# Hybrid mixer blocks, a state-space block and an expert layer

A Trainium2 kernel in Tile, and a series of changes to it. Each change is traced through the code, then its result is given.

The kernel keeps 16 meta positions and 256 tokens channel-major in `X` and runs `block1` layers, a block with a state-space scan and short convolution, and a routed expert layer. `proj` loads weights through rings of tiles, splits them into high and low parts, and sums three matmuls per step in PSUM banks from `pp` ("mm", 4 slots) or `pb` ("big", 4 slots). In the state-space part `dt_chain` builds the running decay sum `Ar` and its key-side transpose `Ak`, `cb_chain` builds the masked products `CB`, `ssd_decay` turns differences of `Ar` into weights `e`, and `ssd_chain` multiplies them with `xdt` into `Y`. The scalar engine does the table functions and high-part copies, the vector engine the elementwise work, and generators interleave the chains with projections. The framework derives the waits between conflicting accesses to a tile from the order in which they are written, and `tc.high_priority` alters only scheduling priority.

## The kernel

This version passes the check below. Parts that the changes do not touch are left out, as marked.

~~~python
from contextlib import ExitStack
import concourse.bass as bass
import concourse.tile as tile
from concourse import mybir
from concourse._compat import with_exitstack
F32 = mybir.dt.float32
F32R = mybir.dt.float32r
I32 = mybir.dt.int32
BF16 = mybir.dt.bfloat16
AF = mybir.ActivationFunctionType
ALU = mybir.AluOpType
AX = mybir.AxisListType
PSUM = bass.MemoryType.PSUM
T = 256
NM = 16
TT2 = T + NM
D = 1024
KD = 8
EPS = 1e-6
BIG = 1e30
AHEAD = 1000
URGENT = 3000
FIRST = 1000000
ROOT_AT = 1
def dram(ap, offset, dims):
    return bass.AP(tensor=ap.tensor, offset=ap.offset + offset, ap=dims)
@with_exitstack
def tile_two_blocks(ctx: ExitStack, tc: tile.TileContext, I, out, dbg=None):
    nc = tc.nc
    V, S, G, PE = nc.vector, nc.scalar, nc.gpsimd, nc.tensor
    dbg = dbg or {}
    cp = ctx.enter_context(tc.tile_pool(name="cp", bufs=1))
    pp = ctx.enter_context(tc.tile_pool(name="pp", bufs=4, space=PSUM))
    pb = ctx.enter_context(tc.tile_pool(name="pb", bufs=4, space=PSUM))
    sp = ctx.enter_context(tc.tile_pool(name="sp", bufs=2))
    rings = {"raw": [], "whi": [], "wlo": []}
    def open_ring(stack, name, raw, split):
        pool = stack.enter_context(tc.tile_pool(name=name, bufs=1, reuse_waits="tile"))
        for tag, n in (("raw", raw), ("whi", split), ("wlo", split)):
            def take(cols_, dt, name=name + tag, n=n):
                return pool.tile([128, cols_], dt, name=name, bufs=n)
            rings[tag] += [take] * n
    def widen_ring(pool, name, n):
        def take(cols_, dt):
            return pool.tile([128, KD * TT2], dt, name=name, bufs=n)[:, :cols_]
        rings["raw"] += [take] * n
    def ring_tile(tag, cols_, dt):
        take = rings[tag].pop(0)
        rings[tag].append(take)
        return take(cols_, dt)
    def raw_tile():
        return ring_tile("raw", 2048, F32)
    def split_tiles():
        return ring_tile("whi", 1024, F32R), ring_tile("wlo", 1024, F32R)
    def bank():
        return pp.tile([128, 512], F32, name="mm")
    def cbank():
        return pb.tile([128, 512], F32, name="big")
    def long_sum():
        return [cbank().rearrange("p (m t) -> p m t", m=2) for _ in range(4)]
    def dump(name, ap):
        if name in dbg:
            nc.sync.dma_start(dbg[name], ap)
    X = cp.tile([128, KD, TT2], F32, name="X")
    open_ring(ctx, "ra", 3, 4)
    hp_ = ctx.enter_context(tc.tile_pool(name="hp", bufs=1, reuse_waits="tile"))
    hh, hl = (hp_.tile([128, KD * TT2], F32R, name=nm).rearrange("p (k t) -> p k t", k=KD) for nm in ("hh", "hl"))
    rw = ctx.enter_context(tc.tile_pool(name="rw", bufs=2, reuse_waits="tile"))
    def raw8(dt=F32, n=TT2):
        return rw.tile([128, KD * TT2], dt, name="rw")[:, :KD * n].rearrange("p (k t) -> p k t", k=KD)
    c1 = ExitStack()
    c1p = c1.enter_context(tc.tile_pool(name="c1p", bufs=1))
    ld_stack = ExitStack()
    ld = ld_stack.enter_context(tc.tile_pool(name="ld", bufs=2))
    with tc.tile_pool(name="ini", bufs=1) as ini:
        ji = ini.tile([128, 256], I32, name="ji")
        ident = cp.tile([128, 128], F32, name="ident")
# ... lines 78 to 80 left out
        quarter = cp.tile([128, 128], F32, name="quarter")
        V.memset(quarter, 0.25 / D)
        warm = cp.tile([128, 1], F32, name="warm")
        eps_c = cp.tile([128, 4], F32, name="eps_c")
# ... lines 85 to 89 left out
        rs = cp.tile([128, TT2], F32, name="rs")
        V.memset(rs[:, 0:NM], 1.0)
        hot = cp.tile([64, 32], F32R, name="hot")
        for b in (0, 32):
            V.tensor_copy(hot[b:b + 32], ident[b:b + 32, b:b + 32])
        rows2 = cp.tile([64, T], F32R, name="rows2")
        V.tensor_scalar(rows2, ji[0:64], 0.0, None, op0=ALU.mult)
        ge = ini.tile([128, 256], F32, name="ge")
        V.tensor_scalar(ge, ji, 0.0, None, op0=ALU.is_ge)
        mask_t = c1p.tile([128, 256], F32, name="mask_t")
        V.tensor_scalar(mask_t, ge, 0.5, 2 * BIG, op0=ALU.subtract, op1=ALU.mult)
        vis = []
        for qt in range(2):
            le = ini.tile([128, 256], F32, name=f"le{qt}")
            V.tensor_scalar(le, ji, 128.0 * qt, None, op0=ALU.is_le)
            vq = c1p.tile([128, 128 * (qt + 1)], F32, name=f"vis{qt}")
            V.tensor_scalar(vq, le[:, :128 * (qt + 1)], 1.0, BIG, op0=ALU.subtract, op1=ALU.mult)
            vis.append(vq)
        kT = c1p.tile([128, 4, T], F32, name="kT")
        kiT = c1p.tile([128, T], F32, name="kiT")
        vext = c1p.tile([128, 2, 4, 130], F32, name="vext")
        V.memset(vext[:, :, :, 128:130], 1.0)
    def mm3(o, wh, wl, xh, xl, start, stop, skip=False):
        PE.matmul(o, lhsT=wh, rhs=xh, start=start, stop=False, skip_group_check=skip)
        PE.matmul(o, lhsT=wh, rhs=xl, start=False, stop=False, skip_group_check=skip)
        PE.matmul(o, lhsT=wl, rhs=xh, start=False, stop=stop, skip_group_check=skip)
    def split(hi, lo, src):
        S.activation(hi, src, AF.Copy)
        V.tensor_tensor(lo, src, hi.bitcast(F32), op=ALU.subtract)
    def split_rows(hl_, src, n):
        S.activation(hl_[0:n], src, AF.Copy)
        V.tensor_tensor(hl_[32:32 + n], src, hl_[0:n].bitcast(F32), op=ALU.subtract)
    def wload(src, a, b, ahead=AHEAD):
        raw = raw_tile()
        v = raw[:, :a * b].rearrange("p (a b) -> p a b", a=a)
        with tc.high_priority(offset=ahead):
            nc.sync.dma_start(v, src)
        return v
    def wsplit(v, a, b, ahead=AHEAD):
        hi, lo = split_tiles()
        h = hi[:, :a * b].rearrange("p (a b) -> p a b", a=a)
        l = lo[:, :a * b].rearrange("p (a b) -> p a b", a=a)
        with tc.high_priority(offset=ahead):
            split(h, l, v)
        return h, l
    def cols(w, c0, n, r0=0, k=KD):
        return w[r0:r0 + 128 * k, c0:c0 + n].rearrange("(k p) c -> p k c", p=128)
    def normed(k, n0, n1):
        return hh[:, k, n0:n1], hl[:, k, n0:n1]
    def proj(w, c0, consume, n0=NM, n1=TT2, per_k=None, x=normed, bank=bank, ws=None):
        raw = None if ws else wload(cols(w, c0, 256), KD, 256)
        wide = n1 - n0 > T
        if wide:
            outs = [bank()[:, :n1 - n0] for _ in range(2)]
        else:
            ps = bank().rearrange("p (m t) -> p m t", m=2)[:, :, :n1 - n0]
            outs = [ps[:, 0], ps[:, 1]]
        ws = ws or {}
        def step(m, k):
            if m not in ws:
                ws[m] = wsplit(raw[:, :, 128 * m:128 * m + 128], KD, 128)
            mm3(outs[m], ws[m][0][:, k], ws[m][1][:, k], *x(k, n0, n1),
                k == 0 and (m == 0 or wide), k == KD - 1, skip=True)
        if per_k:
            for k in range(KD):
                for m in range(2):
                    step(m, k)
                per_k(k)
            for m in range(2 if wide else 0):
                consume(m, outs[m])
        else:
            for m in range(2):
                for k in range(KD):
                    step(m, k)
                if wide:
                    consume(m, outs[m])
        if not wide:
            consume(ps)
    def plain(k):
        pass
# ... lines 170 to 178 left out
    def proj_few(parts, n, n0, n1, x=normed):
        wh, wl = load_few(parts, n)
        ps = bank()[:, :n1 - n0]
        for k in range(KD):
            mm3(ps, wh[:, k], wl[:, k], *x(k, n0, n1), k == 0, k == KD - 1)
        return ps
# ... lines 185 to 216 left out
    later = []
    def flush(keep=0):
        while len(later) > keep:
            f, *a = later.pop(0)
            f(*a)
    def defer(*call):
        flush()
        later.append(call)
    def defer_more(*call):
        later.append(call)
    chains = []
    def tick(n=2):
        for c in chains[:n]:
            if next(c, "end") == "end":
                chains.remove(c)
    def finish(c):
        while c in chains:
            if next(c, "end") == "end":
                chains.remove(c)
    def warm_root(f=AF.Ln):
        tc.keep_in_program_order(S.activation(warm, eps_c[:, 2:3], f))
    def behind(instructions):
        s = ExitStack()
        for i in instructions:
            s.enter_context(tc.issue_after(i.ins))
        return s
    def square_sum(ps, lo=NM, hi=TT2, g=None, fast=True):
        n = hi - lo
        sums = []
        def step(k):
            if k % 2 == 0:
                sums.append(sp.tile([128, 2, T], F32, name="sq", bufs=2)[:, :, :n])
            if g is not None:
                S.activation(sums[-1][:, k % 2], X[:, k, lo:hi], AF.Square, scale=g[:, k:k + 1])
            elif k % 2:
                S.activation(sums[-1], X[:, k - 1:k + 1, lo:hi], AF.Square)
            if k % 2 and k > 1:
                V.tensor_tensor(sums[0], sums[0], sums.pop(), op=ALU.add)
        def total():
            for i in range(2):
                PE.matmul(ps, lhsT=quarter, rhs=sums[0][:, i], start=i == 0, stop=i == 1)
        return (urgent(step) if fast else step), total
    def at_step(n, f):
        return lambda k: f() if k == n else None
    def inv_root_cols(o, v, add=EPS / 4):
        q, z = (sp.tile([128, 2], F32, name=nm)[:, :v.shape[1]] for nm in ("cq", "cz"))
        S.activation(q, v, AF.Sqrt, bias=eps_c[:, 0:1])
        V.reciprocal(o, q)
        V.scalar_tensor_tensor(z, v, add, o, op0=ALU.add, op1=ALU.mult)
        V.tensor_tensor(z, z, q, op=ALU.add)
        V.reciprocal(o, z)
    def urgent(f):
        def g(*a, **k):
            with tc.high_priority(offset=URGENT):
                return f(*a, **k)
        return g
    def inv_root(o, v, add=EPS / 4, bias=0):
        n = v.shape[1]
        q = sp.tile([128, T], F32, name="rq", bufs=1)[:v.shape[0], :n]
        S.activation(q, v, AF.Ln, bias=eps_c[:v.shape[0], bias:bias + 1])
        S.activation(q, q, AF.Exp, scale=-0.5)
        V.scalar_tensor_tensor(o, v, add, q, op0=ALU.add, op1=ALU.mult)
        V.tensor_tensor(o, o, q, op=ALU.mult)
        V.tensor_scalar(o, o, -0.25, 0.75, op0=ALU.mult, op1=ALU.add)
        V.tensor_tensor(o, o, q, op=ALU.mult)
    def scale_split(g, lo=NM, hi=TT2, ks=range(KD)):
        for k in ks:
            hn = sp.tile([128, T], F32, name="hn", bufs=4)[:, :hi - lo]
            V.scalar_tensor_tensor(hn, X[:, k, lo:hi], g[:, k:k + 1], rs[:, lo:hi], op0=ALU.mult, op1=ALU.mult)
            split(hh[:, k, lo:hi], hl[:, k, lo:hi], hn)
    def scaling(g, k0, n=4, ahead=0):
        def step(k):
            if (k + 1) % (KD // n) == 0:
                with tc.high_priority(offset=ahead):
                    scale_split(g, ks=[k0 + k // (KD // n)])
        return step
    class RawSplit:
        def __init__(self, g, before=0):
            self.g, self.lo = g, NM - before
            self.h, self.l = (raw8(F32R, T + before) for _ in range(2))
            if before:
                for dst, src in ((self.h, hh), (self.l, hl)):
                    S.activation(dst[:, :, :before], src[:, :, self.lo:NM].bitcast(F32), AF.Copy)
        def of(self, k, n0=NM, n1=TT2):
            return tuple(r[:, k, n0 - self.lo:n1 - self.lo] for r in (self.h, self.l))
        def __call__(self, p):
            with tc.high_priority(offset=URGENT):
                for k in (2 * p, 2 * p + 1):
                    h, l = self.of(k)
                    g = self.g[:, k:k + 1]
                    last = [S.activation(h, X[:, k, NM:], AF.Copy, scale=g),
                            V.scalar_tensor_tensor(l, X[:, k, NM:], g, h.bitcast(F32), op0=ALU.mult, op1=ALU.subtract)]
            return last
    def conv(o, ps, w, b, taps, n):
        if b is None:
            S.activation(o, ps, AF.Copy, scale=w(taps - 1))
        else:
            S.activation(o, ps, AF.Identity, bias=b, scale=w(taps - 1))
        for j in range(1, taps):
            V.scalar_tensor_tensor(o[:, j:n], ps[:, :n - j], w(taps - 1 - j), o[:, j:n],
                                   op0=ALU.mult, op1=ALU.add)
# ... lines 318 to 328 left out
    def softplus(o, x, tmp):
        e, s, s2 = tmp
        V.tensor_scalar(e, x, -1.0, None, op0=ALU.mult)
        V.tensor_tensor(e, e, x, op=ALU.min)
        S.activation(e, e, AF.Exp)
        log1p_small(o, e, (s, s2))
        V.scalar_tensor_tensor(o, x, 0.0, o, op0=ALU.max, op1=ALU.add)
    def load_rows(name, parts, engs):
        n = sum(r for r, _ in parts)
        rows = sp.tile([128, 128], F32, name="prow")
# ... lines 339 to 342 left out
        def to_columns():
            ps = bank()[:, :n]
            PE.transpose(ps, rows[:n], ident[:n, :n])
            pc = cp.tile([128, n], F32, name=name)
# ... lines 347 to 353 left out
    def load_params(name, parts):
        return load_rows(name, parts, (G,))()
    def vec(ap):
        return ap.rearrange("(m p) -> m p", p=128)
    def mat(ap):
        return ap.rearrange("j (m p) -> (j m) p", p=128)
    with ld_stack:
        with tc.high_priority(offset=FIRST):
            to_columns = load_rows("pg0", [(8, vec(I["norm_mix"][0])), (1, I["inv_freq"])], (nc.sync, G))
        xtok = [ld.tile([128, D], F32, name="xtok") for _ in range(2)]
# ... lines 364 to 366 left out
        with tc.high_priority(offset=FIRST):
            pos_i = ld.tile([128, T], I32, name="pos_i")
# ... lines 369 to 373 left out
        with tc.high_priority(offset=FIRST):
            def angles():
                ang = ld.tile([128, T], F32, name="ang")
# ... lines 377 to 379 left out
                MAGIC = 12582912.0
                nrd = ld.tile([128, T], F32, name="nrd")
# ... lines 382 to 390 left out
            def sines(ang, nrd):
                cos = c1p.tile([128, T], F32, name="cos")
                sin = c1p.tile([128, T], F32, name="sin")
                S.activation(cos, nrd, AF.Sin)
                S.activation(sin, ang, AF.Sin)
                for b in (0, 64):
                    V.tensor_scalar(sin[b:b + 32], sin[b:b + 32], -1.0, None, op0=ALU.mult)
                return cos, sin
# ... lines 399 to 414 left out
        with behind(last):
            cos, sin = sines(*turned)
            meta = ld.tile([16, D], F32, name="meta")
# ... lines 418 to 423 left out
    def params1(l):
        Q = P1[l] = {}
# ... lines 426 to 434 left out
        ifb = Q["ifb"] = cp.tile([128, 8], F32, name=f"ifb{l}")
        G.dma_start(ifb[:, 0:4], dram(I["mlstm_i_bias"][l], 0, [[0, 128], [1, 4]]))
        G.dma_start(ifb[:, 4:8], dram(I["mlstm_f_bias"][l], 0, [[0, 128], [1, 4]]))
        for t_, nm in (("wa", "rglru_w_a"), ("wx", "rglru_w_x")):
            w_ = Q[t_] = b1.tile([128, 4, 128], F32, name=t_)
# ... lines 440 to 443 left out
        sm = b1.tile([128, 3, 4], F32, name="sm")
        splus = b1.tile([128, 4], F32, name="splus")
        nlam = b1.tile([128, 4], F32, name="nlam")
        V.tensor_scalar(nlam, Q["lam"], -1.0, None, op0=ALU.mult)
        softplus(splus, nlam, (sm[:, 0], sm[:, 1], sm[:, 2]))
        for nm, f in (("sc_n", -4.0), ("sc_p", 4.0)):
            Q[nm] = b1.tile([128, 4], F32, name=nm)
            V.tensor_scalar(Q[nm], splus, f, None, op0=ALU.mult)
    def block1(l):
        W = I["w_in"][l]
        g_mix = P1[l]["g_mix"] if l else g0
        cs_r = b1.tile([128, 2, T], F32, name="f2", bufs=6)
        def rope_into(dst, ps, c, s):
            n = ps.shape[1]
            sw = b1.tile([128, 2, T], F32, name="f2", bufs=6)[:, :n]
            for b in range(4):
                a = 32 * (b ^ 1)
                S.activation(sw[32 * b:32 * b + 32], ps[a:a + 32], AF.Copy)
            t1 = b1.tile([128, 2, T], F32, name="f2", bufs=6)[:, :n]
            V.tensor_tensor(t1, ps, c[:, None, :].to_broadcast([128, n, T]), op=ALU.mult)
            V.tensor_tensor(sw, sw, s[:, None, :].to_broadcast([128, n, T]), op=ALU.mult)
            V.tensor_tensor(dst, t1, sw, op=ALU.add)
        halves.clear()
        fours[:] = [f5] * 5 + [r4_] * 4
        qi = f4([128, 4, T])
        aq = f4([128, 4, T])
        warm_root()
        st = bank()[:, :T]
        held = []
        raw = raws["mix"].of
        def q_root():
            total()
            urgent(inv_root)(rs[:, NM:], st)
            for i, t in enumerate((cos, sin)):
                urgent(V.tensor_tensor)(cs_r[:, i], t, rs[:, NM:], op=ALU.mult)
        def rope_raw(dst):
            return lambda ps: rope_into(dst, ps, cs_r[:, 0], cs_r[:, 1])
        def q1_done(ps):
            urgent(rope_raw(qi[:, 0:2]))(held[0])
            rope_raw(qi[:, 2:4])(ps)
        with behind(last if l == 0 else ()):
            step, total = square_sum(st)
            proj(W, 4616, held.append, per_k=step, x=raw, ws=None if l else ws)
            proj(W, 4872, q1_done, per_k=at_step(ROOT_AT, q_root), x=raw)
        ps = proj_few([(W, 5128, 64)], 64, NM, TT2, raw)
        rope_raw(kiT[:, None, :])(ps[:, None, :])
        ps = proj_few([(W, 5192, 8), (W, 2048, 8)], 16, NM, TT2, raw)
        msb = b1.tile([16, T], F32, name="f1", bufs=4)
        V.tensor_tensor(msb, ps[0:16], rs[0:16, NM:], op=ALU.mult)
        proj(W, 3080, rope_raw(aq[:, 0:2]), per_k=scaling(g_mix, 0, 2), x=raw)
        if l == 0:
            params1(0)
        Q = P1[l]
        mcw, mcb, mnm, rcw, rcb, rba, rbx, g_ffn, fcw, fcb, ifb, wa, wx, sc_n, sc_p = (Q[n] for n in (
            "mcw", "mcb", "mnm", "rcw", "rcb", "rba", "rbx", "g_ffn", "fcw", "fcb", "ifb", "wa", "wx",
            "sc_n", "sc_p"))
        bias = []
        def index_chain():
            for qt in range(2):
                n = 128 * (qt + 1)
                acc = b1.tile([128, n], F32, name=f"acc{qt}")
                for hp in (0, 2):
                    for j in range(2):
                        hs = slice(64 * j, 64 * j + 64)
                        ps = cbank().rearrange("p (m t) -> p m t", m=2)[:, :, :n]
                        for i in range(2):
                            PE.matmul(ps[:, i], lhsT=qi[hs, hp + i, 128 * qt:128 * qt + 128], rhs=kiT[hs, :n],
                                      start=True, stop=True)
                        rl = b1.tile([128, 2, T], F32, name="f2", bufs=6)[:, :, :n]
                        S.activation(rl, ps, AF.Relu, scale=0.125)
                        for i in range(2):
                            h = 2 * (hp + i) + j
# ... lines 516 to 520 left out
                m8 = b1.tile([128, 8], F32, name="m8", bufs=2)
# ... lines 522 to 526 left out
                bq = b1.tile([128, n], F32, name=f"bias{qt}")
# ... lines 528 to 532 left out
        def attention_chain():
            for qt, h0, nh in ((0, 0, 8), (1, 0, 4), (1, 4, 4)):
# ... lines 535 to 551 left out
                nm = b1.tile([128, 8], F32, name="nm", bufs=2)[:, :nh]
                V.tensor_reduce(nm, s, axis=AX.X, op=ALU.max, negate=True)
                den = b1.tile([128, 8], F32, name="den", bufs=2)[:, :nh]
# ... lines 555 to 564 left out
                for q in range(2):
# ... lines 566 to 568 left out
                    pt = b1.tile([128, 512], F32, name="f2", bufs=6)
# ... lines 570 to 584 left out
        def gate_chain():
            g3 = b1.tile([128, 3, 2, 4], F32, name="g3")
# ... lines 587 to 597 left out
            lfi = b1.tile([4, 2, T], F32, name="f2", bufs=6)
# ... lines 599 to 614 left out
        def rglru_chain():
            for m in range(4):
# ... lines 617 to 620 left out
                tr = b1.tile([128, 2, T], F32, name="f2", bufs=6)
# ... lines 622 to 625 left out
                a2 = b1.tile([128, T], F32, name="f1", bufs=4)
# ... lines 627 to 638 left out
        def mlstm_chain():
            c_s = 0.25 * 128 ** -0.5
            mst = b1.tile([128, 2, 4, 4], F32, name="mst")
            num = f4([128, 2, 4, 128])
            for hp in range(2):
                Ps = []
                for j in range(2):
# ... lines 646 to 648 left out
                    e = b1.tile([128, 384], F32, name="f15", bufs=4)
# ... lines 650 to 660 left out
                for tt in range(2):
# ... lines 662 to 673 left out
                    for j in range(2):
                        h = 2 * hp + j
                        sqm = b1.tile([128, 128], F32, name="sqm", bufs=2)
# ... lines 677 to 696 left out
            for hp in range(2):
# ... lines 698 to 701 left out
                ya = b1.tile([128, 2, T], F32, name="f2", bufs=6)
# ... lines 703 to 706 left out
        w8 = b1.tile([128, 2, 8], F32, name="w8")
        gi = b1.tile([128, 2, 4], F32, name="gi")
        gf = b1.tile([128, 2, 4], F32, name="gf")
        lf = b1.tile([128, 2, 4], F32, name="lf")
        rows = b1.tile([4, 3, T], F32, name="rows")
        bm = b1.tile([128, 2, 8], F32, name="bm")
        em = b1.tile([128, 2, 4], F32, name="em")
# ... lines 714 to 738 left out
        yBh, yBl = (fp.tile([128, 4, T], F32R, name=nm, bufs=2) for nm in ("yh", "yl"))
        yCh, yCl = (fp.tile([128, 4, T], F32R, name=nm, bufs=2) for nm in ("yh", "yl"))
        def rx_done(c, ps):
            for j in range(2):
                m = 2 * c + j
                conv(xr[:, m], ps[:, j], lambda tap: rcw[:, 4 * tap + m:4 * tap + m + 1], rcb[:, m:m + 1], 4, T)
# ... lines 745 to 754 left out
        def mqk_done(c, ps):
            for j in range(2):
                m = 2 * c + j
                y = b1.tile([128, T], F32, name="f1", bufs=4)
                conv(y, ps[:, j], lambda tap: mcw[:, 8 * tap + m:8 * tap + m + 1], mcb[:, m:m + 1], 4, T)
                th = b1.tile([128, T], F32, name="f1", bufs=4)
# ... lines 761 to 770 left out
        def mo_done(c, ps):
            o = og[:, 2 * c:2 * c + 2]
            S.activation(o, ps, AF.Tanh, scale=0.5)
            for j in range(2):
                V.tensor_scalar(o[:, j], o[:, j], 1.0, mnm[:, 2 * c + j:2 * c + j + 1], op0=ALU.add, op1=ALU.mult)
# ... lines 776 to 783 left out
        for n, i in enumerate((1, 2, 0)):
# ... lines 785 to 789 left out
            if n == 1:
                yAh, yAl = (fp.tile([128, 4, T], F32R, name=nm, bufs=2) for nm in ("yh", "yl"))
            yh, yl = ((yAh, yAl), (yBh, yBl), (yCh, yCl))[i]
            for mp in range(4):
                mg = mgs[mp // 2][:, 2 * (mp % 2):2 * (mp % 2) + 2]
                th = b1.tile([128, 2, T], F32, name="f2", bufs=6)
# ... lines 796 to 810 left out
                if n == 2:
                    mh = b1.tile([128, 2, T], F32R, name="mh", bufs=2)
                    ml = b1.tile([128, 2, T], F32R, name="ml", bufs=2)
# ... lines 814 to 823 left out
        acc = long_sum()
        Wu = I["ffn_up"][l]
        held = []
        step, total = square_sum(st)
        def u_root():
            total()
            urgent(inv_root)(rs[:, NM:], st)
        def with_root(ps):
            h = b1.tile([128, 2, T], F32, name="f2", bufs=6)
            V.tensor_tensor(h, ps, rs[:, None, NM:].to_broadcast([128, 2, T]), op=ALU.mult)
            return h
        def g_done(f, pr, ps):
            for j in range(2):
                m = 2 * f + j
                conv(pr[:, j], ps[:, j], lambda tap: fcw[:, 24 * tap + m:24 * tap + m + 1], fcb[:, m:m + 1], 3, T)
            S.activation(pr, pr, AF.Gelu_apprx_tanh)
        def u_done(f, pr, ps):
            if f != 1:
                flush()
            V.tensor_tensor(pr, pr, ps, op=ALU.mult)
            mh = b1.tile([128, 2, T], F32R, name="mh", bufs=2)
            ml = b1.tile([128, 2, T], F32R, name="ml", bufs=2)
            split(mh, ml, pr)
            if f == 11:
                raws["mix"] = RawSplit(*((P1[1]["g_mix"],) if l == 0 else (g12, 2)))
            (defer if f != 1 else defer_more)(down_step, acc, cols(I["ffn_down"][l], 0, D, 256 * f, 2), f == 0, f == 11, mh, ml, raws["mix"])
        raw = raws["ffn"].of
        proj(Wu, 0, held.append, per_k=step, x=raw)
        proj(Wu, 3072, held.append, per_k=at_step(ROOT_AT, u_root), x=raw)
        for f in range(1, 12):
            pr = b1.tile([128, 2, T], F32, name="f2", bufs=6)
            def g1_done(ps):
                pr0 = b1.tile([128, 2, T], F32, name="f2", bufs=6)
                g_done(0, pr0, with_root(held[0]))
                u_done(0, pr0, with_root(held[1]))
                g_done(1, pr, with_root(ps))
            if f == 1:
                proj(Wu, 256, g1_done, per_k=scaling(g_ffn, 0), x=raw)
            else:
                proj(Wu, 256 * f, lambda ps: g_done(f, pr, ps))
            if f == 1:
                proj(Wu, 3072 + 256, lambda ps: u_done(f, pr, with_root(ps)), per_k=scaling(g_ffn, 4, ahead=300), x=raw)
            else:
                proj(Wu, 3072 + 256 * f, lambda ps: u_done(f, pr, ps))
            if l == 0 and f == 5:
                params1(1)
            if l == 1 and f == 5:
                late_params()
        flush()
        dump(f"x{l}", X)
    P2 = {}
    def late_params():
        j3 = b1.tile([128, 128], I32, name="f1", bufs=4)
# ... lines 877 to 897 left out
        ge = sp.tile([128, 2, 8], F32, name="ge")
# ... lines 899 to 902 left out
        V.tensor_scalar(g_f1e, g_f1e, 0.5, None, op0=ALU.mult)
        V.tensor_tensor(g12, P2["a"][0], P2["b"][0], op=ALU.mult)
        warm_root()
        ps = bank()[:, :NM]
# ... lines 907 to 913 left out
    prow2 = cp.tile([128, 2, 16], F32, name="prow2")
    Dcol = cp.tile([128, 8], F32, name="Dcol")
    g12 = cp.tile([128, 8], F32, name="g12")
    g_f1e = cp.tile([128, 8], F32, name="g_f1e")
    rbias = cp.tile([128, 20], F32, name="rbias")
    wr = cp.tile([128, KD, 20], F32, name="wr")
    before = cp.tile([128, 2, 128], BF16, name="before")
    down4 = cp.tile([128, 4], F32, name="down4")
    with c1:
        b1 = c1.enter_context(tc.tile_pool(name="b1", bufs=1, reuse_waits="tile"))
        fp = c1.enter_context(tc.tile_pool(name="fp", bufs=5, reuse_waits="tile"))
        def f5():
            return fp.tile([128, 4 * T], F32, name="f4")
        halves, fours = [], []
        def r4_():
            if not halves:
                w = raw8().rearrange("p k t -> p (k t)")
                halves.extend((w[:, :4 * T], w[:, 4 * TT2:4 * TT2 + 4 * T]))
            return halves.pop(0)
        def f4(shape):
            f = fours.pop(0)
            fours.append(f)
            return f().rearrange("p (a b c) -> p a b c", a=shape[1], b=shape[2]) if len(shape) == 4 else \
                f()[:, :shape[1] * shape[2]].rearrange("p (a b) -> p a b", a=shape[1])
# ... lines 938 to 943 left out
    bx = ctx.enter_context(tc.tile_pool(name="bx", bufs=1, reuse_waits="tile"))
    b2 = c2.enter_context(tc.tile_pool(name="b2", bufs=1, reuse_waits="tile"))
    W = I["w_in_2"][0]
    g_mix, scv, sbv, ssn, xcw, scn = P2["a"]
    g_f1, g_ffn = P2["b"]
    def roots():
        total()
        urgent(inv_root)(rs[:, NM:], st, EPS * EPS / 4, 1)
        tc.keep_in_program_order(S.activation(na, prow2[:, 1], AF.Exp))
    def residual():
        with tc.issue_after(z_ins[-1].ins):
            inv_root(s1, s1)
        for k in range(KD):
            V.scalar_tensor_tensor(X[:, k, NM:], X[:, k, NM:], g_f1[:, k:k + 1], s1, op0=ALU.mult, op1=ALU.mult)
        dump("xb1", X)
    warm_root()
    st = cbank()[:, :T]
    step, total = square_sum(st, g=g_f1e)
    na = b2.tile([128, 16], F32, name="na")
    s1 = b2.tile([128, T], F32, name="s1")
    Y = b2.tile([128, 16, T], F32, name="Y")
    dtp = b2.tile([128, 3, 16], F32, name="dtp")
    Ar = b2.tile([16, TT2], F32, name="Ar")
    Ak = b2.tile([128, 3, 16], F32, name="Ak")
    xdt = bx.tile([128, 3, D], F32, name="xdt")
    CB = b2.tile([128, 4, 416], F32, name="CB")
    tl = ((0, 128), (128, 256), (256, 272))
    def dt_chain(dts):
        ps = cbank()
        dt = b2.tile([128, 3, 16], F32, name="dt")
        V.memset(dt, 0.0)
# ... lines 975 to 979 left out
        d3 = b2.tile([128, 3, 3, 16], F32, name="d3")
        softplus(dtp, dt, (d3[:, 0], d3[:, 1], d3[:, 2]))
        dA = b2.tile([128, 3, 16], F32, name="dA")
        V.scalar_tensor_tensor(dA, dtp, -1.0, na[:, None, :].to_broadcast([128, 3, 16]), op0=ALU.mult, op1=ALU.mult)
        yield
        yield
        ps = cbank()[0:16, :TT2]
        for i, (a, b) in enumerate(tl):
            PE.transpose(ps[:, a:b], dA[:b - a, i], ident[:b - a, :b - a])
        V.tensor_tensor_scan(Ar, ps, zero[0:16].to_broadcast([16, TT2]), 0.0, op0=ALU.add, op1=ALU.add)
        split_rows(rows2, Ar[:, NM:], 16)
        yield
        ps = cbank()
        for i, (a, b) in enumerate(tl):
            PE.transpose(ps[:b - a, 16 * i:16 * i + 16], Ar[:, a:b], ident[:16, :16])
        V.tensor_copy(Ak[:, 0:2].rearrange("p a b -> p (a b)"), ps[:, 0:32])
        V.tensor_copy(Ak[0:16, 2], ps[0:16, 32:48])
        yield
    def cb_chain():
        yield
        for g in range(4):
            ps = cbank()
            PE.matmul(ps[:, 0:256], lhsT=B2[:, g, 0:128], rhs=C2_[:, g, 16:272], start=True, stop=True)
            PE.matmul(ps[:, 256:400], lhsT=B2[:, g, 128:256], rhs=C2_[:, g, 128:272], start=True, stop=True)
            PE.matmul(ps[0:16, 400:416], lhsT=B2[:, g, 256:272], rhs=C2_[:, g, 256:272], start=True, stop=True)
            V.tensor_tensor(CB[:, g, 0:400], ps[:, 0:400], m_a[:, 0:400], op=ALU.mult)
            V.tensor_tensor(CB[0:16, g, 400:416], ps[0:16, 400:416], m_a[0:16, 400:416], op=ALU.mult)
            if g % 2:
                yield
    def xdt_chain():
        for q in range(2):
            for i, (a, b) in enumerate(tl):
                ps = cbank()[:b - a]
                for m in range(4):
                    PE.transpose(ps[:, 128 * m:128 * m + 128], xs2[:, 4 * q + m, a:b], ident)
                V.tensor_tensor(xdt[:b - a, i, 512 * q:512 * q + 512].rearrange("p (h d) -> p h d", d=64),
                                ps.rearrange("p (h d) -> p h d", d=64),
                                dtp[:b - a, i, 8 * q:8 * q + 8][:, :, None].to_broadcast([b - a, 8, 64]), op=ALU.mult)
            yield
    def ssd_decay(m):
        es = []
        for h in (2 * m, 2 * m + 1):
            ab = cbank()[:, :T]
            PE.matmul(ab, lhsT=hot[:, h:h + 1].to_broadcast([64, 128]), rhs=rows2, start=True, stop=True)
            e = b2.tile([128, 416], F32, name="se", bufs=4)
            S.activation(e[:, 0:256], ab, AF.Relu, bias=Ak[:, 0, h:h + 1], scale=-1.0)
            S.activation(e[:, 256:400], ab[:, 112:256], AF.Relu, bias=Ak[:, 1, h:h + 1], scale=-1.0)
            S.activation(e[0:16, 400:416], ab[0:16, 240:256], AF.Relu, bias=Ak[0:16, 2, h:h + 1], scale=-1.0)
            S.activation(e[:, 0:400], e[:, 0:400], AF.Exp, scale=-1.0)
            S.activation(e[0:16, 400:416], e[0:16, 400:416], AF.Exp, scale=-1.0)
            V.tensor_tensor(e[:, 0:400], e[:, 0:400], CB[:, h // 4, 0:400], op=ALU.mult)
            V.tensor_tensor(e[0:16, 400:416], e[0:16, 400:416], CB[0:16, h // 4, 400:416], op=ALU.mult)
            es.append(e)
        return es
    def ssd_chain():
        es = ssd_decay(0)
        yield
        for m in range(8):
            nxt = ssd_decay(m + 1) if m < 7 else None
            po = cbank()[:, :T]
            for i, (a, b) in enumerate(tl):
                c0, q0 = (0, 256, 400)[i], (0, 112, 240)[i]
                for j in range(2):
                    h = 2 * m + j
                    PE.matmul(po[64 * j:64 * j + 64, q0:T], lhsT=xdt[:b - a, i, 64 * h:64 * h + 64],
                              rhs=es[j][:b - a, c0:c0 + T - q0], start=i == 0, stop=i == 2, skip_group_check=True)
            V.scalar_tensor_tensor(Y[:, m], xs2[:, m, NM:], Dcol[:, m:m + 1], po, op0=ALU.mult, op1=ALU.add)
            es = nxt
            yield
    def xbc_done(m, ps):
        y = b2.tile([128, TT2], F32, name="cy", bufs=3)
        conv(y, ps, lambda tap: scv[:, 16 * tap + m:16 * tap + m + 1], sbv[:, m:m + 1], 4, TT2)
        th = b2.tile([128, TT2], F32, name="cth", bufs=2)
        S.activation(th, y, AF.Tanh, scale=0.5)
        dst = xs2[:, m] if m < 8 else (B2[:, m - 8] if m < 12 else C2_[:, m - 12])
        V.scalar_tensor_tensor(dst, th, 1.0, y, op0=ALU.add, op1=ALU.mult)
    def xbc(c):
        proj(W, 1024 + 256 * c, lambda m, ps: xbc_done(2 * c + m, ps), 0, TT2, plain if c == 4 else None)
    held = []
    def sc_units(c):
        x = normed if c else raws["mix"].of
        gcs = [b2.tile([128, 258], F32, name="gc", bufs=3) for _ in range(2)]
        def c_done(m, ps):
            if c == 0:
                held.append(ps)
            elif c == 1:
                V.tensor_tensor(gcs[m], ps, rs[:, 14:], op=ALU.mult)
            else:
                S.activation(gcs[m], ps, AF.Copy)
        proj(W, 4112 + 256 * c, c_done, 14, TT2, (step, scaling(g12, 4, ahead=300), None, None)[c],
             raws["mix"].of if c < 2 else normed, cbank if c == 1 else bank)
        yield
        def h_done(m, ps):
            if c == 0 and len(held) < 4:
                held.append(ps)
                return
            gc = gcs[m]
            mm_ = 2 * c + m
            if c == 0:
                V.tensor_tensor(gc, held[m], rs[:, 14:], op=ALU.mult)
                V.tensor_tensor(gc, gc, rs[:, 14:], op=ALU.mult)
            V.tensor_tensor(gc, gc, ps, op=ALU.mult)
            y = Y[:, 8 + mm_]
            S.activation(y, gc[:, 2:258], AF.Copy, scale=xcw[:, 16 + mm_:17 + mm_])
            for j in (1, 2):
                V.scalar_tensor_tensor(y, gc[:, 2 - j:258 - j], xcw[:, 8 * (2 - j) + mm_:8 * (2 - j) + mm_ + 1], y,
                                       op0=ALU.mult, op1=ALU.add)
        proj(W, 5136 + 256 * c, h_done, 14, TT2, at_step(ROOT_AT, roots) if c == 0 else None, x)
        yield
        def b_done(ps):
            o = Y[:, 8 + 2 * c:10 + 2 * c]
            if c == 0:
                for m in range(2):
                    h_done(m, held[2 + m])
                V.tensor_tensor(o, o, rs[:, None, NM:].to_broadcast([128, 2, T]), op=ALU.mult)
            V.tensor_tensor(o, o, ps, op=ALU.mult)
        if c == 0:
            proj(W, 3088, b_done, per_k=scaling(g12, 0, ahead=300), x=x, bank=cbank)
        else:
            proj(W, 3088 + 256 * c, b_done)
        yield
    sc0, sc1 = sc_units(0), sc_units(1)
# ... lines 1102 to 1105 left out
    zw = b2.tile([128, 2, 64], F32, name="zw")
    tc.keep_in_program_order(V.memset(zw, 0.0))
    V.memset(zw[:, 0, 32:33], 1.0 / 256)
    V.memset(zw[0:64, 1, 32:33], 1.0 / 64)
    V.memset(zw[64:128, 1, 33:34], 1.0 / 64)
    m_a = b2.tile([128, 416], F32, name="m_a")
    ji2 = b2.tile([128, 416], I32, name="ji2")
    G.iota(ji2[:, 0:256], pattern=[[1, 256]], base=NM, channel_multiplier=-1)
    G.iota(ji2[:, 256:400], pattern=[[1, 144]], base=0, channel_multiplier=-1)
    G.iota(ji2[:, 400:416], pattern=[[1, 16]], base=0, channel_multiplier=-1)
    tc.keep_in_program_order(V.tensor_scalar(m_a, ji2, 0.0, 0.25, op0=ALU.is_ge, op1=ALU.mult))
    for c in (4, 5):
        xbc(c)
    ps = cbank()[:, :T]
    step, total = square_sum(ps, fast=False)
    for k in range(KD):
        step(k)
    total()
    S.activation(s1, ps, AF.Copy)
    xbc(6)
    ps = proj_few([(W, 3072, 16)], 16, 0, TT2)
    dts = b2.tile([16, TT2], F32, name="dts")
    S.activation(dts, ps[0:16], AF.Copy)
    xbc(7)
    dtc = dt_chain(dts)
# ... lines 1131 to 1144 left out
    hot64 = b2.tile([64, 1024], F32R, name="hot64")
    V.tensor_copy(hot64.rearrange("p (r c) -> p r c", c=64),
                  hot[:, 0:16].bitcast(F32)[:, :, None].to_broadcast([64, 16, 64]))
    epsg = b2.tile([32, 2], F32, name="epsg")
    V.memset(epsg[:, 0:1], EPS)
    V.memset(epsg[:, 1:2], 16 * EPS)
    def group_stat(ms, rg, ssd):
        st = bank()[0:32, :T]
        for i, m in enumerate(ms):
            sq = sp.tile([128, 2, T], F32, name="sq", bufs=2)[:, 0]
# ... lines 1155 to 1157 left out
        r = sp.tile([32, T], F32, name="rq", bufs=1)
# ... lines 1159 to 1161 left out
    def norm_out(p, n, rg):
        yh = b2.tile([128, 2, T], F32R, name="mh", bufs=2)
        yl = b2.tile([128, 2, T], F32R, name="ml", bufs=2)
# ... lines 1165 to 1176 left out
    def tokens(q):
        res = []
        for tt in range(2):
            ps = bank()
            for i in range(4):
                PE.transpose(ps[:, 128 * i:128 * i + 128], X[:, 4 * q + i, NM + 128 * tt:NM + 128 * tt + 128], ident)
            res.append(ps)
        return res
    def token_split(q, banks, uh, ul, keep=None):
        cs = slice(512 * q, 512 * q + 512)
        for tt, ps in enumerate(banks):
            split(uh[:, tt, cs], ul[:, tt, cs], ps)
            if keep is not None:
                S.activation(keep[:, tt, cs], ps, AF.Copy)
    def token_tiles():
        return tuple(raw8(F32R, T).rearrange("p (a k) t -> p a (k t)", a=2) for _ in range(2))
    def router_sums(p):
        if not router:
# ... lines 1195 to 1197 left out
            t = bx.tile([128, 3, D], F32, name="xdt")
# ... lines 1199 to 1201 left out
        sq = sp.tile([128, 2, T], F32, name="sq", bufs=2)
# ... lines 1203 to 1218 left out
    def z_done(c, ps):
        o = b2.tile([128, 2, T], F32, name="zs", bufs=2)
        z_ins.append(S.activation(o, ps, AF.Tanh, scale=0.5))
        V.scalar_tensor_tensor(o, o, 1.0, ps, op0=ALU.add, op1=ALU.mult)
        y = Y[:, 2 * c:2 * c + 2]
        V.tensor_tensor(y, y, o, op=ALU.mult)
    rgs = [b2.tile([64, T], F32R, name=f"rg{i}") for i in range(2)]
# ... lines 1226 to 1250 left out
    b3 = ctx.enter_context(tc.tile_pool(name="b3", bufs=1, reuse_waits="tile"))
    g_fin = []
    def next_a():
        a = router["a"].pop(0)
        router["a"].append(a)
        return a
    def columns():
        j5 = next_a().bitcast(I32)
        G.iota(j5, pattern=[[1, 512]], base=-512, channel_multiplier=0)
        column = b3.tile([128, D], F32, name="yh")[:, :512]
        G.tensor_copy(column, j5)
        return column
    first = ExitStack()
    first.enter_context(tc.high_priority(offset=2 * URGENT))
    logits = sp.tile([128, T], F32, name="rq", bufs=1)[0:20]
    S.activation(logits, router["pt"], AF.Copy)
    rc = b3.tile([128, 2], F32, name="rc")
    xtok = router["x"]
    inv_root_cols(rc, router["st"])
    lg = b3.tile([128, 2, 20], F32, name="lg")
# ... lines 1271 to 1275 left out
    r1 = b3.tile([128, 8, 2], F32, name="r1")
    r4 = b3.tile([128, 8, 2, 4], F32, name="r4")
    def b4(x):
        return x[:, :, None].to_broadcast([128, 2, 4])
    def first_max(oh, v, mx):
        V.tensor_tensor(r4[:, 7], v, b4(mx), op=ALU.is_equal)
        V.tensor_tensor(r4[:, 7], r4[:, 7], down4[:, None, :].to_broadcast([128, 2, 4]), op=ALU.mult)
        V.tensor_reduce(r1[:, 7], r4[:, 7], axis=AX.X, op=ALU.max)
        for o in oh:
            V.tensor_tensor(o, r4[:, 7], b4(r1[:, 7]), op=ALU.is_equal)
    gl = lg[:, :, 0:4]
    goh = b3.tile([128, 2, 4], F32, name="goh")
    goh16 = b3.tile([128, 2, 4], BF16, name="goh16")
# ... lines 1289 to 1294 left out
    rank = b3.tile([128, 2], F32, name="rank")
    far = b3.tile([128, 2], F32, name="far")
    column_of = b3.tile([128, 2, 2], F32, name="column_of")
# ... lines 1298 to 1337 left out
    cw = b3.tile([128, 2, 5], F32, name="cw")
    V.tensor_copy(cw[:, :, 4:5], rc[:, :, None])
    most = b3.tile([1, 1], F32, name="most")
    mosti = b3.tile([1, 1], I32, name="mosti")
    big = [[cbank() for _ in range(2)] for _ in range(2)]
    def mm3_tok(o, xh, xl, wh, wl, start, stop):
        PE.matmul(o, lhsT=xh, rhs=wh, start=start, stop=False)
        PE.matmul(o, lhsT=xl, rhs=wh, start=False, stop=False)
        PE.matmul(o, lhsT=xh, rhs=wl, start=False, stop=stop)
    def groups_in(p):
        sel = [b3.tile([128, 512], F32R, name="sel", bufs=2) for _ in range(2)]
# ... lines 1349 to 1358 left out
        xh, xl = (b3.tile([128, KD, 512], F32R, name=nm) for nm in ("xh", "xl"))
# ... lines 1360 to 1368 left out
    def group_weights(g, sel):
        selt = b3.tile([128, T], F32R, name="selt", bufs=2)
        cs = b3.tile([128, 5], F32, name="cs", bufs=2)
# ... lines 1372 to 1391 left out
    def group_out(acc, selt):
        yh = b3.tile([128, D], F32R, name="yh")
        yl = b3.tile([128, D], F32R, name="yl")
# ... lines 1395 to 1407 left out
    def moe_pass(p):
# ... lines 1409 to 1413 left out
        for g in range(4):
# ... lines 1415 to 1418 left out
            for j in range(4):
# ... lines 1420 to 1447 left out
                def turn(acc, e, a):
# ... lines 1449 to 1451 left out
                    hth = b3.tile([128, 4, 128], F32R, name="hth", bufs=2)
                    htl = b3.tile([128, 4, 128], F32R, name="htl", bufs=2)
# ... lines 1454 to 1470 left out
    fs = b3.tile([128, 2, 3], F32, name="fs")
    rf = b3.tile([128, 2], F32, name="rf")
    def last_norm():
        warm_root(AF.Sqrt)
        y = [b3.tile([128, D], F32, name=nm) for nm in ("yh", "yl")]
# ... lines 1476 to 1497 left out
_INS = ['x', 'positions', 'norm_mix', 'w_in', 'mlstm_conv_w', 'mlstm_conv_b', 'mlstm_i_bias', 'mlstm_f_bias',
# ... lines 1499 to 1504 left out
_OUTS = [((1, 256, 1024), 'float32')]
def inv_freq():
    import numpy as _np
    f = (10000.0 ** (-_np.arange(0, 64, 2, dtype=_np.float64) / 64)).astype(_np.float32)
    return _np.ascontiguousarray(_np.tile(f, 4)[None])
def kernel(**inputs):
# ... lines 1511 to 1517 left out
    for name in _INS + ["inv_freq"]:
        a = inv_freq() if name == "inv_freq" else _np.ascontiguousarray(inputs[name])
        arrays[f"in_{name}_dram"] = a
        args[name] = nc.dram_tensor(f"in_{name}_dram", a.shape, _mybir.dt.from_np(a.dtype), kind="ExternalInput").ap()
    outs = []
    for i, (shape, dtype) in enumerate(_OUTS):
        dt = _mybir.dt.from_np(_np.dtype(dtype))
        outs.append(nc.dram_tensor(f"out_{i}_dram", shape, dt, kind="ExternalOutput").ap())
# ... lines 1526 to 1530 left out
~~~

## The check

Each version is built for the chip and then run in the instruction-level simulator with its race detector on. The run must end, and the outputs must be finite and agree with the reference within bounds. A version can fail by a data race (a PSUM bank conflict among them), a semaphore race, a deadlock, NaN or inf, wrong values, a read of memory that it has not written, or a refusal by the build. The simulator fills memory that was never written with NaN and refuses most reads of bytes that still belong to an earlier tile. Tile gives a tile its slot at its first write; tiles of one tag take their slots in the order in which the code first writes them, while other ready work may be reordered; a deadlock over slots is found when the kernel is built.

## Change 1, to the kernel above

~~~diff
--- before.py
+++ after.py
@@ -1022,11 +1022,14 @@
             ab = cbank()[:, :T]
             PE.matmul(ab, lhsT=hot[:, h:h + 1].to_broadcast([64, 128]), rhs=rows2, start=True, stop=True)
             e = b2.tile([128, 416], F32, name="se", bufs=4)
-            S.activation(e[:, 0:256], ab, AF.Relu, bias=Ak[:, 0, h:h + 1], scale=-1.0)
-            S.activation(e[:, 256:400], ab[:, 112:256], AF.Relu, bias=Ak[:, 1, h:h + 1], scale=-1.0)
-            S.activation(e[0:16, 400:416], ab[0:16, 240:256], AF.Relu, bias=Ak[0:16, 2, h:h + 1], scale=-1.0)
-            S.activation(e[:, 0:400], e[:, 0:400], AF.Exp, scale=-1.0)
-            S.activation(e[0:16, 400:416], e[0:16, 400:416], AF.Exp, scale=-1.0)
+            V.scalar_tensor_tensor(e[:, 0:256], ab, Ak[:, 0, h:h + 1], m_a[:, 0:256],
+                                   op0=ALU.subtract, op1=ALU.min)
+            V.scalar_tensor_tensor(e[:, 256:400], ab[:, 112:256], Ak[:, 1, h:h + 1], m_a[:, 256:400],
+                                   op0=ALU.subtract, op1=ALU.min)
+            V.scalar_tensor_tensor(e[0:16, 400:416], ab[0:16, 240:256], Ak[0:16, 2, h:h + 1],
+                                   m_a[0:16, 400:416], op0=ALU.subtract, op1=ALU.min)
+            S.activation(e[:, 0:400], e[:, 0:400], AF.Exp)
+            S.activation(e[0:16, 400:416], e[0:16, 400:416], AF.Exp)
             V.tensor_tensor(e[:, 0:400], e[:, 0:400], CB[:, h // 4, 0:400], op=ALU.mult)
             V.tensor_tensor(e[0:16, 400:416], e[0:16, 400:416], CB[0:16, h // 4, 400:416], op=ALU.mult)
             es.append(e)
~~~

In ssd_decay the three Relu activations become vector instructions that subtract Ak from ab and take the minimum with m_a, and Exp loses its scale of -1.0. Two things are to be checked: whether the bound from m_a leaves unaltered every exponent whose CB entry is nonzero, and whether ab minus Ak reaches Exp with the sign that the old Relu and scale pair gave.

`dA` is `dtp`, a softplus, times -1.0 times `na`, an Exp, so its running sum `Ar` never rises. The matmul of `hot` with `rows2` puts `Ar` at query position t = 16 + q into `ab`, and `Ak` holds `Ar` at key position s. `m_a` is 0.25 where `ji2` is at least 0, which is s at or before t, and 0 elsewhere; `cb_chain` multiplies `CB` by the same slices. Where `CB` can be nonzero, `ab` minus `Ak` is at most 0 but for rounding, below 0.25, so the minimum returns it unaltered. Where s is after t, the minimum is 0 but for rounding, Exp gives about 1, and the 0 in `CB` makes the product 0.

The removed pair computed Relu(`Ak` - `ab`) and then Exp with scale -1.0, which is exp(`ab` - `Ak`) for visible keys. The new `op0=ALU.subtract` takes `ab` minus the scalar and Exp has no scale, so the sign agrees. Only `ab` lies in PSUM, and the Trainium skill, "PSUM — Partial Sum Buffer", allows one tensor input from there.

Verdict: it passes the check.

Result: the version passed the check.

## Change 2, on top of change 1

~~~diff
--- before.py
+++ after.py
@@ -1116,7 +1116,8 @@
     G.iota(ji2[:, 0:256], pattern=[[1, 256]], base=NM, channel_multiplier=-1)
     G.iota(ji2[:, 256:400], pattern=[[1, 144]], base=0, channel_multiplier=-1)
     G.iota(ji2[:, 400:416], pattern=[[1, 16]], base=0, channel_multiplier=-1)
-    tc.keep_in_program_order(V.tensor_scalar(m_a, ji2, 0.0, 0.25, op0=ALU.is_ge, op1=ALU.mult))
+    tc.keep_in_program_order(V.tensor_scalar(m_a, ji2, 0.0, None, op0=ALU.is_ge))
+    V.tensor_scalar(m_a, m_a, 0.5, 2 * BIG, op0=ALU.subtract, op1=ALU.mult)
     for c in (4, 5):
         xbc(c)
     ps = cbank()[:, :T]
~~~

m_a, formerly 0 or 0.25, becomes a 0 or 1 mask that a second, in-place tensor_scalar turns into minus or plus BIG. Two things are to be checked: whether every reader of m_a, cb_chain's products into CB included, is right with the new values, and whether the second tensor_scalar, outside tc.keep_in_program_order, is ordered before all those readers.

The first instruction leaves 1 or 0 in `m_a`, and the second gives (1 - 0.5) * 2e30 = 1e30 for visible keys and -1e30 for masked ones. In `ssd_decay` that works: a visible difference is below 1e30, and a masked one becomes -1e30, whose Exp is 0. But `cb_chain` still runs `V.tensor_tensor(CB[:, g, 0:400], ps[:, 0:400], m_a[:, 0:400], op=ALU.mult)`. Visible entries of `CB` were `ps` times 0.25 and are now `ps` times 1e30.

The second `tensor_scalar` reads and writes `m_a` itself, and the chains' reads are tracked against that write, so every reader waits for the final values. The order is right; the values are not.

`ssd_chain` sums `xdt` times these weights into `po`, and the decay on the diagonal is 1, so all 256 columns of `Y[:, m]` reach the scale of 1e30. `z_done` only multiplies `Y` by a gate. `group_stat` then takes one `sq` tile per block `m`; the lines that fill it are left out, but its name and its place in the norm say that it holds the square of `Y[:, m]`. Any value above about 1.8e19 overflows float32 when squared, so the whole 128 by 256 block becomes inf.

Verdict: it produces NaN or inf.

Result: the version produced NaN or inf.

~~~text
NonfiniteError: dt.float32@Y_11762_set:[[4096, 128], [1, 256]]_acted has 32768 nonfinite elements, 100%
~~~

## Change 3, to the kernel above

~~~diff
--- before.py
+++ after.py
@@ -992,8 +992,8 @@
         ps = cbank()
         for i, (a, b) in enumerate(tl):
             PE.transpose(ps[:b - a, 16 * i:16 * i + 16], Ar[:, a:b], ident[:16, :16])
-        V.tensor_copy(Ak[:, 0:2].rearrange("p a b -> p (a b)"), ps[:, 0:32])
-        V.tensor_copy(Ak[0:16, 2], ps[0:16, 32:48])
+        V.tensor_scalar(Ak[:, 0:2].rearrange("p a b -> p (a b)"), ps[:, 0:32], -1.0, None, op0=ALU.mult)
+        V.tensor_scalar(Ak[0:16, 2], ps[0:16, 32:48], -1.0, None, op0=ALU.mult)
         yield
     def cb_chain():
         yield
~~~

The two copies of the transposed Ar from PSUM into Ak become multiplications by -1.0, so Ak holds the negated values. Two things are to be checked: whether the Relu biases and scales in ssd_decay agree with the sign that Ak now carries, and whether the two tensor_scalar writes still cover every element of Ak that is read later.

`dtp` comes from `softplus` and `na` from Exp, so `dA` is at most 0 and the scan makes `Ar` negative and falling. `ab` holds `Ar` at query t. `ssd_decay` still runs `AF.Relu` with `bias=Ak[:, 0, h:h + 1], scale=-1.0`, which is Relu(`Ak` - `ab`). With `Ak` now equal to -`Ar`(s), the argument is -`Ar`(s) - `Ar`(t), a sum of two nonnegative numbers. Exp with scale -1.0 then gives exp(`Ar`(s) + `Ar`(t)), while the decay is exp(`Ar`(t) - `Ar`(s)). Each visible weight is too small by the factor exp(2 `Ar`(s)). On the diagonal it should be 1 and is exp(2 `Ar`(t)).

The first `tensor_scalar` fills 32 columns on 128 partitions, which are `Ak[:, 0:2]`, and the second fills `Ak[0:16, 2]`. The three biases read exactly those parts, and the transposes have written all 48 source columns, so nothing unwritten is read.

All numbers stay finite. `ssd_chain` sums `xdt` with the wrong weights into `po`, which goes into `Y[:, m]`, so the state-space term is lost for later tokens and the output is wrong.

Verdict: it gives wrong values.

Result: the version gave wrong values.

~~~text
output 0 (1, 256, 1024): relative error 6.288e-01 (under 2e-2 is asked for); farthest at (0, 71, 974): 28.5778865814209 for -11.892229080200195
~~~

## Change 4, on top of change 1

~~~diff
--- before.py
+++ after.py
@@ -1002,8 +1002,8 @@
             PE.matmul(ps[:, 0:256], lhsT=B2[:, g, 0:128], rhs=C2_[:, g, 16:272], start=True, stop=True)
             PE.matmul(ps[:, 256:400], lhsT=B2[:, g, 128:256], rhs=C2_[:, g, 128:272], start=True, stop=True)
             PE.matmul(ps[0:16, 400:416], lhsT=B2[:, g, 256:272], rhs=C2_[:, g, 256:272], start=True, stop=True)
-            V.tensor_tensor(CB[:, g, 0:400], ps[:, 0:400], m_a[:, 0:400], op=ALU.mult)
-            V.tensor_tensor(CB[0:16, g, 400:416], ps[0:16, 400:416], m_a[0:16, 400:416], op=ALU.mult)
+            S.activation(CB[:, g, 0:400], ps[:, 0:400], AF.Copy, scale=0.25)
+            S.activation(CB[0:16, g, 400:416], ps[0:16, 400:416], AF.Copy, scale=0.25)
             if g % 2:
                 yield
     def xdt_chain():
@@ -1069,7 +1069,7 @@
                 V.tensor_tensor(gcs[m], ps, rs[:, 14:], op=ALU.mult)
             else:
                 S.activation(gcs[m], ps, AF.Copy)
-        proj(W, 4112 + 256 * c, c_done, 14, TT2, (step, scaling(g12, 4, ahead=300), None, None)[c],
+        proj(W, 4112 + 256 * c, c_done, 14, TT2, (step, scaling(g12, 4), None, None)[c],
              raws["mix"].of if c < 2 else normed, cbank if c == 1 else bank)
         yield
         def h_done(m, ps):
@@ -1116,7 +1116,8 @@
     G.iota(ji2[:, 0:256], pattern=[[1, 256]], base=NM, channel_multiplier=-1)
     G.iota(ji2[:, 256:400], pattern=[[1, 144]], base=0, channel_multiplier=-1)
     G.iota(ji2[:, 400:416], pattern=[[1, 16]], base=0, channel_multiplier=-1)
-    tc.keep_in_program_order(V.tensor_scalar(m_a, ji2, 0.0, 0.25, op0=ALU.is_ge, op1=ALU.mult))
+    tc.keep_in_program_order(V.tensor_scalar(m_a, ji2, 0.0, None, op0=ALU.is_ge))
+    V.tensor_scalar(m_a, m_a, 0.5, 2 * BIG, op0=ALU.subtract, op1=ALU.mult)
     for c in (4, 5):
         xbc(c)
     ps = cbank()[:, :T]
~~~

CB is now filled by scalar copies scaled by 0.25, m_a becomes minus or plus BIG, and the scaling(g12, 4) call in sc_units drops its ahead=300. Two things are to be checked: whether the minimum with m_a in ssd_decay makes every masked product of e and CB zero, and whether scale_split's hn, hh and hl writes stay free of slot deadlock at ordinary priority.

`m_a` becomes (1 - 0.5) * 2e30 = 1e30 for visible keys and -1e30 for masked ones, and the in-place write precedes its readers by tracked access. `cb_chain` no longer reads it, so only `ssd_decay` does. For a visible key the minimum returns `ab` - `Ak`. For a masked one it returns -1e30, and Exp of that is 0. `CB` is now unmasked, but the three matmuls write columns 0:400 and `ps[0:16, 400:416]`, the ranges copied, so its entries are finite and 0 times them is 0. The factor 0.25 moves into `scale=0.25`.

`scaling(g12, 4)` acts at k = 1, 3, 5, 7 of the first projection of `sc1` and splits channel groups 4 to 7. Each step writes one `hn` of 4 slots, and the only readers are the two instructions of `split` written right after it. Their inputs `X`, `g12` and `rs` come from earlier code. The surrounding matmuls read `raws["mix"].of`, since c is below 2, and not `hh` or `hl`. No `hn` release waits on that projection, so no circle can form at offset 0.

Verdict: it passes the check.

Result: the version passed the check.

## Change 5, to the kernel above

~~~diff
--- before.py
+++ after.py
@@ -992,8 +992,8 @@
         ps = cbank()
         for i, (a, b) in enumerate(tl):
             PE.transpose(ps[:b - a, 16 * i:16 * i + 16], Ar[:, a:b], ident[:16, :16])
-        V.tensor_copy(Ak[:, 0:2].rearrange("p a b -> p (a b)"), ps[:, 0:32])
-        V.tensor_copy(Ak[0:16, 2], ps[0:16, 32:48])
+        V.tensor_scalar(Ak[:, 0:2].rearrange("p a b -> p (a b)"), ps[:, 0:32], -1.0, None, op0=ALU.mult)
+        V.tensor_scalar(Ak[0:16, 2], ps[0:16, 32:48], -1.0, None, op0=ALU.mult)
         yield
     def cb_chain():
         yield
@@ -1022,13 +1022,12 @@
             ab = cbank()[:, :T]
             PE.matmul(ab, lhsT=hot[:, h:h + 1].to_broadcast([64, 128]), rhs=rows2, start=True, stop=True)
             e = b2.tile([128, 416], F32, name="se", bufs=4)
-            S.activation(e[:, 0:256], ab, AF.Relu, bias=Ak[:, 0, h:h + 1], scale=-1.0)
-            S.activation(e[:, 256:400], ab[:, 112:256], AF.Relu, bias=Ak[:, 1, h:h + 1], scale=-1.0)
-            S.activation(e[0:16, 400:416], ab[0:16, 240:256], AF.Relu, bias=Ak[0:16, 2, h:h + 1], scale=-1.0)
-            S.activation(e[:, 0:400], e[:, 0:400], AF.Exp, scale=-1.0)
-            S.activation(e[0:16, 400:416], e[0:16, 400:416], AF.Exp, scale=-1.0)
-            V.tensor_tensor(e[:, 0:400], e[:, 0:400], CB[:, h // 4, 0:400], op=ALU.mult)
-            V.tensor_tensor(e[0:16, 400:416], e[0:16, 400:416], CB[0:16, h // 4, 400:416], op=ALU.mult)
+            S.activation(e[:, 0:256], ab, AF.Exp, bias=Ak[:, 0, h:h + 1])
+            S.activation(e[:, 256:400], ab[:, 112:256], AF.Exp, bias=Ak[:, 1, h:h + 1])
+            S.activation(e[0:16, 400:416], ab[0:16, 240:256], AF.Exp, bias=Ak[0:16, 2, h:h + 1])
+            V.scalar_tensor_tensor(e[:, 0:400], e[:, 0:400], BIG, CB[:, h // 4, 0:400], op0=ALU.min, op1=ALU.mult)
+            V.scalar_tensor_tensor(e[0:16, 400:416], e[0:16, 400:416], BIG, CB[0:16, h // 4, 400:416],
+                                   op0=ALU.min, op1=ALU.mult)
             es.append(e)
         return es
     def ssd_chain():
~~~

Ak is stored negated, and ssd_decay applies Exp directly to ab with Ak as bias, then caps the result at BIG while multiplying by CB. Two things are to be checked: whether masked entries whose Exp grows very large still contribute a finite zero after the cap and CB, and whether every use of Ak as a bias matches its new sign.

For a masked key s after query t the argument of Exp is `Ar`(t) - `Ar`(s), the sum of `dtp` * `na` over s - t positions, every term nonnegative. The Relu that held this side at 0 is gone. The second activation pairs `ab[:, 112:256]`, queries 128 to 271, with keys 128 to 255, so a key lies up to 127 positions ahead; the first block reaches 111 and the third 15. Float32 Exp overflows above about 88.7, a mean step of 0.70 over 127 positions. Softplus of 0 alone is 0.69, and `na` multiplies it for each head with no printed bound. The far corner of the triangle leaves `S.activation(e[:, 256:400], ab[:, 112:256], AF.Exp, bias=Ak[:, 1, h:h + 1])` as inf, before the later vector instruction can apply `BIG`.

The sign itself agrees: `ab` plus a negated `Ak` is the decay exponent in all three biases.

Carried on, the minimum would make inf 1e30 and the 0 in `CB` would make it 0. What the version breaks is the check's rule against inf.

Verdict: it produces NaN or inf.

Result: the version produced NaN or inf.

~~~text
NonfiniteError: dt.float32@big_13054_set+112:[[512, 128], [1, 144]]_acted has 1554 nonfinite elements, 8.430989583333332%
~~~

## Change 6, on top of change 4

~~~diff
--- before.py
+++ after.py
@@ -1097,7 +1097,7 @@
                 V.tensor_tensor(o, o, rs[:, None, NM:].to_broadcast([128, 2, T]), op=ALU.mult)
             V.tensor_tensor(o, o, ps, op=ALU.mult)
         if c == 0:
-            proj(W, 3088, b_done, per_k=scaling(g12, 0, ahead=300), x=x, bank=cbank)
+            proj(W, 3088, b_done, per_k=scaling(g12, 0), x=x, bank=cbank)
         else:
             proj(W, 3088 + 256 * c, b_done)
         yield
~~~

The scaling(g12, 0) call in the 3088 projection of sc_units drops ahead=300, so those scale_split steps are scheduled at ordinary priority. Two things are to be checked: whether the hn tiles and cbank slots can still be granted and released without a circular wait, and whether the hh and hl columns are written before the first projection that reads them through normed.

The 3088 projection spans 256 columns, so it holds one `cbank` slot, freed when `b_done` reads `ps`. The four "mm" slots are held by the four entries of `held`, which `b_done` consumes. Its matmuls read `raws["mix"].of`, not `hh`. At k = 1, 3, 5, 7 `scaling(g12, 0)` splits channel groups 0 to 3, each through one `hn` of 4 slots, read only by the two instructions of `split` that follow. These need `X`, `g12` and `rs`; `rs` comes from `roots`, written in the second projection of `sc0`, with its own `st`. So neither `b_done` nor a bank waits for `hn`, and `hn` waits for no bank of this projection. No circle exists at offset 0.

The removed offset alters priority only. The calls are written in the same places, and the dependencies on `hh` and `hl` are taken from the written order of accesses. Each matmul fed by `normed` therefore waits for the Copy into `hh[:, k, lo:hi]` and the subtraction into `hl[:, k, lo:hi]` written before it, wherever the scheduler places those two.

Verdict: it passes the check.

Result: the version passed the check.

## Change 7, on top of change 4

~~~diff
--- before.py
+++ after.py
@@ -284,11 +284,10 @@
             hn = sp.tile([128, T], F32, name="hn", bufs=4)[:, :hi - lo]
             V.scalar_tensor_tensor(hn, X[:, k, lo:hi], g[:, k:k + 1], rs[:, lo:hi], op0=ALU.mult, op1=ALU.mult)
             split(hh[:, k, lo:hi], hl[:, k, lo:hi], hn)
-    def scaling(g, k0, n=4, ahead=0):
+    def scaling(g, k0, n=4):
         def step(k):
             if (k + 1) % (KD // n) == 0:
-                with tc.high_priority(offset=ahead):
-                    scale_split(g, ks=[k0 + k // (KD // n)])
+                scale_split(g, ks=[k0 + k // (KD // n)])
         return step
     class RawSplit:
         def __init__(self, g, before=0):
@@ -479,7 +478,7 @@
         def rope_raw(dst):
             return lambda ps: rope_into(dst, ps, cs_r[:, 0], cs_r[:, 1])
         def q1_done(ps):
-            urgent(rope_raw(qi[:, 0:2]))(held[0])
+            rope_raw(qi[:, 0:2])(held[0])
             rope_raw(qi[:, 2:4])(ps)
         with behind(last if l == 0 else ()):
             step, total = square_sum(st)
@@ -861,8 +860,10 @@
                 proj(Wu, 256, g1_done, per_k=scaling(g_ffn, 0), x=raw)
             else:
                 proj(Wu, 256 * f, lambda ps: g_done(f, pr, ps))
+                if f == 2:
+                    flush(1)
             if f == 1:
-                proj(Wu, 3072 + 256, lambda ps: u_done(f, pr, with_root(ps)), per_k=scaling(g_ffn, 4, ahead=300), x=raw)
+                proj(Wu, 3072 + 256, lambda ps: u_done(f, pr, with_root(ps)), per_k=scaling(g_ffn, 4), x=raw)
             else:
                 proj(Wu, 3072 + 256 * f, lambda ps: u_done(f, pr, ps))
             if l == 0 and f == 5:
@@ -1097,7 +1098,7 @@
                 V.tensor_tensor(o, o, rs[:, None, NM:].to_broadcast([128, 2, T]), op=ALU.mult)
             V.tensor_tensor(o, o, ps, op=ALU.mult)
         if c == 0:
-            proj(W, 3088, b_done, per_k=scaling(g12, 0, ahead=300), x=x, bank=cbank)
+            proj(W, 3088, b_done, per_k=scaling(g12, 0), x=x, bank=cbank)
         else:
             proj(W, 3088 + 256 * c, b_done)
         yield
~~~

The change removes scaling's ahead parameter and its raised priorities, drops urgent from the first rope in q1_done, and adds flush(1) after the gate projection when f is 2. Two things are to be checked: whether flush(1) issues down_step calls in an order that acc, mh, ml and the weight rings allow, and whether rope_into's f2 tiles and held[0]'s bank are released without a circular wait.

At f = 1, `g1_done` calls `u_done(0, ...)`, which defers the first `down_step`, and `u_done(1, ...)` adds the second with `defer_more`, so `later` holds two. At f = 2 `flush(1)` issues only the first, the one with the start flag for `acc`. `u_done(2, ...)` then runs `flush()`, which issues the second, before it takes a new `mh` and `ml`. The order on `acc` stays 0, 1, 2, and both holders of the two `mh` slots have their readers written before the third write. `flush(1)` stands between two `proj` calls, so every ring tile of the gate projection already has its matmuls written.

In `q1_done` the two ropes take `sw` and `t1` each, four "f2" tiles; with `cs_r` that is 5 of 6. `st`, `held[0]` and `ps` take 3 of 4 "mm" slots. The first rope needs `held[0]` and `cs_r`, both written earlier, and nothing of the second rope, so both are released in written order.

The printed `scaling` steps read earlier-written `X`, gains and `rs`, while their projections read raw splits, so no `hn` waits on them.

Verdict: it passes the check.

Result: the version passed the check.

## Change 8, on top of change 1

~~~diff
--- before.py
+++ after.py
@@ -1002,8 +1002,8 @@
             PE.matmul(ps[:, 0:256], lhsT=B2[:, g, 0:128], rhs=C2_[:, g, 16:272], start=True, stop=True)
             PE.matmul(ps[:, 256:400], lhsT=B2[:, g, 128:256], rhs=C2_[:, g, 128:272], start=True, stop=True)
             PE.matmul(ps[0:16, 400:416], lhsT=B2[:, g, 256:272], rhs=C2_[:, g, 256:272], start=True, stop=True)
-            V.tensor_tensor(CB[:, g, 0:400], ps[:, 0:400], m_a[:, 0:400], op=ALU.mult)
-            V.tensor_tensor(CB[0:16, g, 400:416], ps[0:16, 400:416], m_a[0:16, 400:416], op=ALU.mult)
+            S.activation(CB[:, g, 0:400], ps[:, 0:400], AF.Copy, scale=0.25)
+            S.activation(CB[0:16, g, 400:416], ps[0:16, 400:416], AF.Copy, scale=0.25)
             if g % 2:
                 yield
     def xdt_chain():
~~~

cb_chain now fills CB by scalar copies scaled by 0.25 in place of products with m_a, while m_a keeps its values of 0 and 0.25. Two things are to be checked: whether the masked positions still reach ssd_chain with zero weight in e, and whether the minimum with m_a in ssd_decay leaves the exponents of visible positions unaltered.

`ab` - `Ak` is `Ar`(t) - `Ar`(s). `Ar` is a running sum of `dA`, which is at most 0, so for a masked key, s after t, this difference is at least 0. `m_a` is 0 there, the minimum gives 0, and `S.activation(e[:, 0:400], e[:, 0:400], AF.Exp)` gives 1. In the version it starts from, the 0 that removed these keys came from `m_a` in the products into `CB`. Now `S.activation(CB[:, g, 0:400], ps[:, 0:400], AF.Copy, scale=0.25)` keeps the full product at every position. So `e` times `CB` gives each future key its undecayed weight.

For visible keys the difference is at most 0 but for rounding and `m_a` is 0.25, so their exponents are unaltered, and the scale of 0.25 in `CB` is right.

`ssd_chain` sums whole blocks: `po[64 * j:64 * j + 64, q0:T]` contracts all keys of a tile for every query column from `q0` on. At q = 0, where t is 16, the first tile adds keys 17 to 127, which is 111 future keys at decay 1. Such keys enter `Y[:, m]` at nearly every query, finite but not causal, and the output is wrong.

Verdict: it gives wrong values.

Result: the version gave wrong values.

~~~text
output 0 (1, 256, 1024): relative error 1.073e+00 (under 2e-2 is asked for); farthest at (0, 86, 821): 15.845192909240723 for -30.5905818939209
~~~
